# A change to a kernel

A Trainium2 kernel in Tile for eight cores. Each change is traced through the code before it is run; then its result is given, and at the end why.

## The inputs

From the reference program:

~~~python
D_MODEL = 1024
BATCH = 1
SEQ = 256
DEPTH = 1
DEC_BATCH = 1
DEC_SEQ = 1024
PAST_LEN = 128
N_META = 16
ATTN_WIDTH = D_MODEL // 2
POOL_WIDTH = D_MODEL // 2
MIX_WIDTH = ATTN_WIDTH + POOL_WIDTH
N_ATTN_HEADS = 4
ATTN_DV = ATTN_WIDTH // N_ATTN_HEADS
ATTN_DQK = ATTN_DV // 2
QK_COLS = N_ATTN_HEADS * 2 * ATTN_DQK
POOL_WINDOWS = (2, 4, 8, 16)
N_POOL_GROUPS = len(POOL_WINDOWS)
POOL_GROUP = POOL_WIDTH // N_POOL_GROUPS
IN_COLS = 2 * QK_COLS + ATTN_WIDTH + POOL_WIDTH
D_FF = 2816
N_BUCKETS = 32
MAX_DISTANCE = 128
Q_BLOCK = 128
EPS = 1e-6
kernel_name = "hymba_diffattn_pool_macaron_encoder"
_drawn_inputs = setup_float32
def setup_float32(seed: int = 0) -> dict:
    key = jax.random.key(0)
    ks = jax.random.split(key, 32)
    f32 = jnp.float32
    def nrm(k, shape, scale):
        return jax.random.normal(k, shape, f32) * scale
    def gain(k, shape):
        return 1.0 + 0.02 * jax.random.normal(k, shape, f32)
    return {
        "x_prompt": nrm(ks[0], (BATCH, SEQ, D_MODEL), 1.0),
        "x_sample": nrm(ks[1], (DEC_BATCH, DEC_SEQ, D_MODEL), 1.0),
        "meta_tokens": nrm(ks[2], (N_META, D_MODEL), 1.0),
        "rel_bias_table": nrm(ks[3], (N_BUCKETS, N_ATTN_HEADS), 0.5),
        "norm_ffn1": gain(ks[4], (DEPTH, D_MODEL)),
        "ffn1_w_gate": nrm(ks[5], (DEPTH, D_MODEL, D_FF), D_MODEL ** -0.5),
        "ffn1_w_up": nrm(ks[6], (DEPTH, D_MODEL, D_FF), D_MODEL ** -0.5),
        "ffn1_w_down": nrm(ks[7], (DEPTH, D_FF, D_MODEL), D_FF ** -0.5),
        "norm_mix": gain(ks[8], (DEPTH, D_MODEL)),
        "w_in": nrm(ks[9], (DEPTH, D_MODEL, IN_COLS), D_MODEL ** -0.5),
        "lambda_q1": nrm(ks[10], (DEPTH, ATTN_DQK), 0.1),
        "lambda_k1": nrm(ks[11], (DEPTH, ATTN_DQK), 0.1),
        "lambda_q2": nrm(ks[12], (DEPTH, ATTN_DQK), 0.1),
        "lambda_k2": nrm(ks[13], (DEPTH, ATTN_DQK), 0.1),
        "subln_gain": gain(ks[14], (DEPTH, ATTN_DV)),
        "pool_w": nrm(ks[15], (DEPTH, N_POOL_GROUPS, POOL_GROUP, POOL_GROUP), POOL_GROUP ** -0.5),
        "pool_scale": 1.0 + 0.1 * jax.random.normal(ks[16], (DEPTH, POOL_WIDTH), f32),
        "w_out": nrm(ks[17], (DEPTH, MIX_WIDTH, D_MODEL), MIX_WIDTH ** -0.5),
        "norm_ffn2": gain(ks[18], (DEPTH, D_MODEL)),
        "ffn2_w_gate": nrm(ks[19], (DEPTH, D_MODEL, D_FF), D_MODEL ** -0.5),
        "ffn2_w_up": nrm(ks[20], (DEPTH, D_MODEL, D_FF), D_MODEL ** -0.5),
        "ffn2_w_down": nrm(ks[21], (DEPTH, D_FF, D_MODEL), D_FF ** -0.5),
        "norm_final": gain(ks[22], (D_MODEL,)),
    }
def setup_float32(seed=0):
    import zlib
    import numpy as np
    out = dict(_drawn_inputs(seed))
    spreads = {}
    factors = {'norm_ffn1': 5.617,
     'norm_mix': 2.991,
     'lambda_q1': 200.0,
     'subln_gain': 119.135,
     'norm_ffn2': 25.93,
     'norm_final': 22.502,
     'lambda_q2': 64.0,
     'lambda_k2': 33.496,
     'pool_scale': 7.147}
    for name, (base, spread) in spreads.items():
        noise = np.random.default_rng([zlib.crc32(name.encode()), seed]).standard_normal(out[name].shape)
        drawn = base * np.exp(spread * noise) if base else spread * noise
        out[name] = __import__('jax').numpy.asarray(drawn.astype(out[name].dtype))
    for name, factor in factors.items():
        out[name] = (out[name] * factor).astype(out[name].dtype)
    return out
def setup_inputs():
    return {k: jnp.asarray(v).astype(jnp.bfloat16) for k, v in setup_float32(0).items()}
~~~

## The kernel

This version passes the check below.

~~~python
import math
import numpy as np
import concourse.bass as bass
import concourse.tile as tile
from concourse import mybir
from concourse.replica_groups import get_hbm_peer
BF = mybir.dt.bfloat16
FH = mybir.dt.float16
F32 = mybir.dt.float32
AF = mybir.ActivationFunctionType
ALU = mybir.AluOpType
PSUM = bass.MemoryType.PSUM
CORES8 = ("core_a", "core_b", "hbm")
GROUPS = [list(range(8))]
EPS = 1e-6
LNEXP = "natural_log_exp_and_others"
SILU = "silu_and_others"
NR = 162
NQ = 160
NLINE = 2304
MSCALE = 2.0 ** -6
def input_shard_spec():
    return {
        "x_sample": (None, ("core_a", "core_b"), None),
        "x_prompt": (None, ("core_a", "core_b"), None),
        "meta_tokens": (("core_a", "core_b"), None),
        "ffn1_w_gate": (None, None, "hbm"),
        "ffn1_w_up": (None, None, "hbm"),
        "ffn1_w_down": (None, "hbm", None),
    }
def _bucket(rel):
    ret = np.where(rel > 0, 16, 0)
    n = np.abs(rel)
    nf = np.maximum(n, 1).astype(np.float32)
    large = 8 + (np.log(nf / np.float32(8)) / np.float32(math.log(16.0)) * np.float32(8)).astype(np.int32)
    large = np.minimum(large, 15)
    return ret + np.where(n < 8, n, large)
def _onehot():
    rel = np.arange(NLINE) - 1039
    b = _bucket(rel)
    return (b[None, :] == np.arange(32)[:, None]).astype(np.float32)
def _counts():
    out = np.zeros((8, 4, NQ), np.float32)
    for r in range(8):
        for g, w in enumerate((2, 4, 8, 16)):
            for base, n, length, lo in ((16 + 128 * r, 128, 1040, 0), (16 + 32 * r, 32, 272, 128)):
                pos = base + np.arange(n)
                c = np.clip(pos + w // 2, 0, length) - np.clip(pos - w // 2, 0, length)
                out[r, g, lo:lo + n] = 1.0 / c
    return out.reshape(8, 4 * NQ)
def kernel(tc, ins, outs):
    nc = tc.nc
    act, dve, pe, pool, sp = nc.scalar, nc.vector, nc.tensor, nc.gpsimd, nc.sync
    DOWN = 0.5 / MSCALE
    with tc.tile_pool(name="const", bufs=1) as cp, tc.tile_pool(name="gu", bufs=8) as gup, tc.tile_pool(
        name="dn", bufs=4
    ) as dnp, tc.tile_pool(name="work", bufs=1) as wk, tc.tile_pool(name="rot", bufs=2) as rot, tc.tile_pool(
        name="psO", bufs=2, space=PSUM
    ) as pO, tc.tile_pool(name="psS", bufs=2, space=PSUM) as pS, tc.tile_pool(name="psA", bufs=2, space=PSUM) as pA:
        def bank(pool_):
            return pool_.tile([128, 512], F32, name="bk", tag="t")
        def quads(pool_):
            return pool_.tile([128, 4, 128], F32, name="bk4", tag="t")
        def two():
            return pS.tile([128, 2, 512], F32, name="bk2", tag="t")
        ms_cm = tc.manual_schedule(engines={mybir.EngineType.PE, mybir.EngineType.DVE, mybir.EngineType.Activation, mybir.EngineType.Pool})
        ms_cm.__enter__()
        xs = wk.tile([128, 2, 1024], BF, name="xs", tag="hall")
        xp = wk.tile([68, 1024], BF, name="xp", tag="xp0")
        vecs = cp.tile([38, 128], BF, name="vecs")
        sp.dma_start(out=xs[:], in_=ins["x_sample"][0].rearrange("(s p) f -> p s f", s=2))
        act.dma_start(out=vecs[0:8, :], in_=ins["norm_ffn1"][0].rearrange("(k p) -> k p", p=128))
        for i, q in enumerate((act, pool)):
            sp.dma_start(out=xp[34 * i:34 * i + 32, :], in_=ins["x_prompt"][0][32 * i:32 * i + 32, :])
            q.dma_start(out=xp[34 * i + 32:34 * i + 34, :], in_=ins["meta_tokens"][2 * i:2 * i + 2, :])
        act.preload_act_table_set(LNEXP)
        def load_w(nm, c, n=256):
            t = gup.tile([128, 8, 256], BF, name="w", tag="w")
            ld = sp.dma_start(out=t[:, :, 0:n], in_=ins[nm][0].rearrange("(k p) f -> p k f", p=128)[:, :, c * 256:c * 256 + n])
            return t, ld
        def load_gu(pref, c, n=256):
            return [load_w(pref + nm, c, n) for nm in ("_w_gate", "_w_up")]
        def load_dn2(c):
            t = dnp.tile([128, 22, 256], BF, name="wd", tag="wd")
            ld = sp.dma_start(out=t[:], in_=ins["ffn2_w_down"][0].rearrange("(f p) d -> p f d", p=128)[:, :, c * 256:(c + 1) * 256])
            return t, ld
        gu1 = [load_gu("ffn1", c) for c in range(4)]
        idb = cp.tile([128, 128], BF, name="idb")
        pool.memset(idb[:], 1.0)
        pool.affine_select(out=idb[:], in_=idb[:], pattern=[[-1, 128]], compare_op=ALU.is_equal, fill=0.0, base=0, channel_multiplier=1)
        pid = pool.partition_id()
        par_p = pid % 2
        par_d = dve.partition_id() % 2
        idr = cp.tile([128, 128], FH, name="idr")
        pool.memset(idr[:], 1.0)
        pool.affine_select(out=idr[:], in_=idr[:], pattern=[[1, 128]], compare_op=ALU.is_equal, fill=0.0, base=-127, channel_multiplier=1)
        ones = cp.tile([128, 128], BF, name="ones")
        dve.memset(ones[:], 1.0)
        onef = cp.tile([1, 1], F32, name="onef")
        dve.memset(onef[:], 1.0)
        epsc = cp.tile([128, 1], F32, name="epsc")
        dve.memset(epsc[:], EPS)
        G1, G2, G3, G4, GS, GP = 0, 8, 16, 24, 32, 33
        oneh = nc.inline_tensor(_onehot().astype(np.float32), name="bucket_onehot")
        cnts = nc.inline_tensor(_counts(), name="pool_counts")
        tab = cp.tile([32, 4], BF, name="tab")
        pool.dma_start(out=tab[:], in_=ins["rel_bias_table"][:, :])
        oh = wk.tile([32, 1472], BF, name="oh", tag="recv")
        pool.dma_start(out=oh[:, 0:1168], in_=oneh[:, bass.ds(pid * (-128) + 896, 1168)])
        pool.dma_start(out=oh[:, 1168:1472], in_=oneh[:, bass.ds(pid * (-32) + 992, 304)])
        vec2 = cp.tile([30, 128], BF, name="vec2")
        o = 0
        for name, n in (("norm_mix", 8), ("norm_ffn2", 8), ("norm_final", 8), ("subln_gain", 1), ("pool_scale", 4)):
            src = ins[name][:] if len(ins[name].shape) == 1 else ins[name][0]
            pool.dma_start(out=vec2[o:o + n, :], in_=src.rearrange("(k p) -> k p", p=128))
            o += n
        lamv = cp.tile([128, 4, 64], BF, name="lamv")
        for i, nm in enumerate(("lambda_q1", "lambda_k1", "lambda_q2", "lambda_k2")):
            pool.dma_start(out=lamv[:, i, :], in_=ins[nm][:, :].to_broadcast([128, 64]))
        rc = cp.tile([128, 4, NQ], F32, name="rc")
        pool.dma_start(out=rc[:].rearrange("p g t -> p (g t)"), in_=cnts[bass.ds(pid, 1), :].to_broadcast([128, 4 * NQ]))
        pw = cp.tile([128, 4, 128], BF, name="pw")
        pool.dma_start(out=pw[:], in_=ins["pool_w"][0].rearrange("g c d -> c g d"))
        psc = cp.tile([128, 512], BF, name="psc")
        pool.dma_start(out=psc[:], in_=ins["pool_scale"][:, :].to_broadcast([128, 512]))
        pws = cp.tile([128, 4, 128], FH, name="pws")
        npws = wk.tile([128, 4, 128], FH, name="npws", tag="ptmp")
        gv = cp.tile([128, 38], F32, name="gv")
        gs8 = cp.tile([128, 1], F32, name="gs8")
        def rms_scale(pss, n, name, scaled=True):
            lg = wk.tile([128, n], F32, name="lg" + name, tag="rm")
            act.activation(lg[:], pss, AF.Ln, bias=epsc[:], scale=1.0 / 1024)
            rs = wk.tile([128, n], F32, name="rs" + name, tag="rs")
            ex = act.activation(rs[:], lg[:], AF.Exp, scale=-0.5)
            if not scaled:
                return rs, None, ex
            rm = wk.tile([128, n], F32, name="rm" + name, tag="rm")
            dve.tensor_scalar(out=rm[:], in0=rs[:], scalar1=MSCALE, scalar2=None, op0=ALU.mult)
            return rs, rm, ex
        def ffn_up(src, n, chunks, stats, emit_m, fp, ko=range(8), nf=22, ahead=lambda: None):
            f = 0
            scales = None
            last = None
            for (wg, wu), cols in chunks:
                for j in range(cols // 128):
                    ps = [bank((pO, pA)[f % 2])[:, 0:n] for _ in range(2)]
                    order = [(k, i) for k in ko for i in range(2)] if scales is None else [(k, i) for i in range(2) for k in ko]
                    for k, i in order:
                        pe.matmul(ps[i], lhsT=(wg, wu)[i][0][:, k, j * 128:(j + 1) * 128], rhs=src[:, k], start=k == ko[0], stop=k == ko[-1])
                    if scales is None:
                        scales = stats()
                    if f == nf - 1:
                        ahead()
                    t1 = fp.tile([128, n], F32, name="t1")
                    t2 = fp.tile([128, n], F32, name="t2")
                    sg = fp.tile([128, n], F32, name="sg")
                    dve.tensor_tensor(out=t1[:], in0=ps[0], in1=scales[0][:], op=ALU.mult)
                    last = act.activation(sg[:], t1[:], AF.Silu)
                    dve.tensor_tensor(out=t2[:], in0=ps[1], in1=scales[1][:], op=ALU.mult)
                    emit_m(f, t2, sg)
                    f += 1
            with tc.issue_after(last.ins):
                act.preload_act_table_set(LNEXP)
        N2 = 2 * NR
        xT = wk.tile([128, 8, 2, NR], BF, name="xT", tag="big0")
        xg = wk.tile([128, 8, N2], FH, name="xg", tag="big1")
        sqx = wk.tile([128, 8, N2], BF, name="sqx", tag="h1")
        m = wk.tile([128, 11, 2, NR], FH, name="m", tag="m")
        warm = bank(pO)
        for _ in range(36):
            pe.matmul(warm[:, 0:128], lhsT=ones[:], rhs=ones[:], start=True, stop=True)
        pv = warm[:, 128:256].bitcast(BF)
        pe.transpose(pv[:, 0:8], vecs[0:8, :], idb[0:8, 0:8])
        dve.tensor_copy(gv[:, 0:8], pv[:, 0:8])
        f1_cm = tc.tile_pool(name="f1", bufs=2)
        f1 = f1_cm.__enter__()
        if True:
            pts = []
            banks = [t.bitcast(BF) for t in (two()[:, 0, :], two()[:, 0, :], bank(pA)[:])]
            for k0, k1 in ((0, 3), (3, 6), (6, 8)):
                pt = banks[len(pts)][:, 0:6 * NR].rearrange("p (k s t) -> p k s t", k=3, s=2)
                for k in range(k0, k1):
                    for i in range(2):
                        pe.transpose(pt[:, k - k0, i, 0:128], xs[:, i, k * 128:(k + 1) * 128], idb[:])
                for k in range(k0, k1):
                    pe.transpose(pt[:, k - k0, :, 128:NR], xp[:, k * 128:(k + 1) * 128], idb[0:68, 0:68])
                for k in range(k0, k1):
                    dve.tensor_scalar(out=xg[:, k, :], in0=pt[:, k - k0].rearrange("p s t -> p (s t)"), scalar1=gv[:, G1 + k:G1 + k + 1], scalar2=None, op0=ALU.mult)
                act.activation(sqx[:, k0:k1, :], pt[:, 0:k1 - k0].rearrange("p k s t -> p k (s t)"), AF.Square)
                pts.append((pt, k0, k1))
            def stats1():
                pt, k0, k1 = pts.pop()
                act.activation(xT[:, k0:k1], pt[:, 0:k1 - k0], AF.Copy)
                pss = bank(pA)[:, 0:N2]
                for k in range(8):
                    pe.matmul(pss, lhsT=ones[:], rhs=sqx[:, k, :], start=k == 0, stop=k == 7)
                rs, rm, ex = rms_scale(pss, N2, "1")
                act.preload_act_table_set(SILU)
                return rs, rm
            def side_vecs():
                pv2 = two()[:, 0, :].bitcast(BF)
                pe.transpose(pv2[:, 0:29], vec2[0:29, :], idb[0:29, 0:29])
                dve.tensor_copy(gv[:, 8:37], pv2[:, 0:29])
                dve.tensor_scalar(out=gs8[:], in0=gv[:, GS:GS + 1], scalar1=0.8, scalar2=None, op0=ALU.mult)
            lsb = wk.tile([4, 1472], BF, name="lsb", tag="hall")
            lineS = nc.dram_tensor("bias_line_s", [4, 1168], BF)
            lineP = nc.dram_tensor("bias_line_p", [4, 304], BF)
            def side_line():
                for i in range(0, 1472, 1024):
                    n = min(1024, 1472 - i)
                    pl = two()
                    for j in range(0, n, 512):
                        nn = min(512, n - j)
                        pe.matmul(pl[0:4, j // 512, 0:nn], lhsT=tab[:], rhs=oh[:, i + j:i + j + nn], start=True, stop=True)
                    dve.tensor_copy(lsb[:, i:i + n], pl[0:4].rearrange("p b j -> p (b j)")[:, 0:n])
                pool.dma_start(out=lineS[:, :], in_=lsb[:, 0:1168])
                pool.dma_start(out=lineP[:, :], in_=lsb[:, 1168:1472])
            Wr = cp.tile([128, 4, 1040], BF, name="Wr")
            Wpr = cp.tile([128, 272], BF, name="Wpr")
            coef = cp.tile([128, 2], F32, name="coef")
            epso = cp.tile([128, 1], F32, name="epso")
            def lambda_work():
                lp = cp.tile([128, 2, 64], F32, name="lp")
                lsum = cp.tile([128, 2], F32, name="lsum")
                lam = cp.tile([128, 3], F32, name="lam")
                dve.tensor_tensor(out=lp[:], in0=lamv[:, 0::2, :], in1=lamv[:, 1::2, :], op=ALU.mult)
                dve.tensor_reduce(out=lsum[:], in_=lp[:], axis=mybir.AxisListType.X, op=ALU.add)
                le = cp.tile([128, 2], F32, name="le")
                act.activation(le[:], lsum[:], AF.Exp)
                dve.scalar_tensor_tensor(out=lam[:, 0:1], in0=le[:, 0:1], scalar=0.2, in1=le[:, 1:2], op0=ALU.add, op1=ALU.subtract)
                act.activation(lam[:, 2:3], lam[:, 0:1], AF.Abs)
                dve.tensor_scalar(out=lam[:, 1:2], in0=lam[:, 2:3], scalar1=1.0, scalar2=None, op0=ALU.add)
                dve.reciprocal(out=coef[:, 0:1], in_=lam[:, 1:2])
                dve.scalar_tensor_tensor(out=coef[:, 1:2], in0=lam[:, 0:1], scalar=-1.0, in1=coef[:, 0:1], op0=ALU.mult, op1=ALU.mult)
                dve.tensor_tensor(out=pws[:], in0=pw[:], in1=psc[:].rearrange("p (g d) -> p g d", g=4), op=ALU.mult)
                dve.tensor_scalar(out=npws[:], in0=pws[:], scalar1=-1.0, scalar2=None, op0=ALU.mult)
                dve.scalar_tensor_tensor(out=epso[:], in0=coef[:, 0:1], scalar=EPS, in1=coef[:, 0:1], op0=ALU.mult, op1=ALU.mult)
            dn1, dn2 = [], []
            win, wvp = {}, []
            def load_wvp(i):
                t = dnp.tile([128, 8, 512], BF, name="wvp", tag="wd")
                wvp.append(t)
                return sp.dma_start(out=t[:], in_=ins["w_in"][0].rearrange("(k p) f -> p k f", p=128)[:, :, i * 512:(i + 1) * 512])
            def chunks1():
                for c in range(6):
                    if c < 4:
                        yield gu1[c], 256
                    else:
                        yield gu1[c], 256 if c < 5 else 128
                    if c == 0:
                        for pt, k0, k1 in pts:
                            act.activation(xT[:, k0:k1], pt[:, 0:k1 - k0], AF.Copy)
                        for i in range(2):
                            t = dnp.tile([128, 11, 512], BF, name="wd1", tag="wd")
                            sp.dma_start(out=t[:], in_=ins["ffn1_w_down"][0].rearrange("(f p) d -> p f d", p=128)[:, :, i * 512:(i + 1) * 512])
                            dn1.append(t)
                        gu1.append(load_gu("ffn1", 4))
                    if c == 2:
                        side_vecs()
                    if c == 3:
                        side_line()
                    if c == 1:
                        gu1.append(load_gu("ffn1", 5, 128))
                    if c >= 2:
                        for i in {2: (2, 3), 3: (0, 1)}.get(c, ()):
                            win[i] = load_w("w_in", i)[0]
                        if c == 4:
                            load_wvp(2)
            def emit_m1(f, t2, sg):
                for i, off in ((0, par_d * NR), (1, NR - par_d * NR)):
                    dve.tensor_tensor(out=m[:, f, i, :], in0=t2[:, bass.ds(off, NR)], in1=sg[:, bass.ds(off, NR)], op=ALU.mult)
            begun = []
            def down(ps, d, i, fs):
                for f in fs:
                    pe.matmul(ps, lhsT=dn1[d // 4][:, f, d % 4 * 128:d % 4 * 128 + 128], rhs=m[:, f, i, :], start=f == 0, stop=f == 10)
            def ahead1():
                for d in range(2):
                    begun.append(bank(pA)[:, 0:NR])
                    down(begun[d], d, 1, range(10))
            ffn_up(xg, N2, chunks1(), stats1, emit_m1, f1, nf=11, ahead=ahead1)
        f1_cm.__exit__(None, None, None)
        h1 = wk.tile([128, 8, NR], F32, name="h1", tag="h1")
        ug = wk.tile([128, 8, NR], FH, name="ug", tag="ug")
        xch = wk.tile([128, 8, NR], F32, name="xch", tag="xch")
        recv = wk.tile([128, 8, NR], F32, name="recv", tag="recv")
        r2 = wk.tile([128, 8, NR], F32, name="r2", tag="h2")
        with tc.collective(replica_groups=GROUPS, shared_outs=[recv[:]], sems=4, alternate_barrier_sems=True) as cc:
            for d in range(8):
                ps = bank((pA, pO)[d % 2])[:, 0:NR] if d > 1 else begun[d]
                down(ps, d, 1, range(11) if d > 1 else (10,))
                xc = act.activation(xch[:, d, :], ps, AF.Copy, scale=DOWN)
                if d == 3:
                    xcp = xc
                    lambda_work()
            for arm in tc.SwitchCoreId([mybir.EngineType.Pool], n=128):
                peer = get_hbm_peer(arm.pa)
                for i in range(4):
                    cc.remote_dma(
                        recv[:, 2 * i:2 * i + 2, :], xch[:, 2 * i:2 * i + 2, :], remote_sem=cc.sems[i],
                        pid=peer.peer_pid, routing_id=peer.peer_routing_id, dma_engine_mask=peer.peer_dma_mask,
                    )
            for i in range(4):
                cc.wait_inc(cc.sems[i], 16, acquire=[recv[:, 2 * i:2 * i + 2, :]])
        radds = []
        for i in range(4):
            sl = slice(2 * i, 2 * i + 2)
            radds.append(pool.tensor_tensor(out=r2[:, sl, :], in0=recv[:, sl, :], in1=xT[:, sl, bass.ds(par_p, 1), :].squeeze(2), op=ALU.add))
        pss = bank(pA)[:, 0:NR]
        sqs = []
        sqh = wk.tile([128, 8, NR], BF, name="sqh", tag="xch2")
        def sum_squares(d):
            pe.matmul(pss, lhsT=ones[:], rhs=sqs[d], start=d == 0, stop=d == 7)
        for d in range(8):
            ps = bank((pO, pA)[d % 2])[:, 0:NR]
            down(ps, d, 0, range(11))
            dve.scalar_tensor_tensor(out=h1[:, d, :], in0=ps, scalar=DOWN, in1=r2[:, d, :], op0=ALU.mult, op1=ALU.add)
            dve.tensor_scalar(out=ug[:, d, :], in0=h1[:, d, :], scalar1=gv[:, G2 + d:G2 + d + 1], scalar2=None, op0=ALU.mult)
            sq = sqh[:, d, :]
            act.activation(sq, h1[:, d, :], AF.Square)
            sqs.append(sq)
            if d >= 2:
                sum_squares(d - 2)
        def hold(ld, ins_):
            tc.add_manual_dep(ld.ins, ins_.ins.name, mybir.DependencyInfo(mybir.DependencyClass.Sync, mybir.DependencyReason.DATA), reason="prefetch behind the exchange")
        hold(sp.dma_start(out=Wr[:], in_=bass.AP(lineS, 0, [[1, 128], [1168, 4], [1, 1040]])), xcp)
        for b in range(4):
            hold(sp.dma_start(out=Wpr[32 * b:32 * b + 32, :], in_=bass.AP(lineP, (3 - b) * 304, [[1, 32], [1, 272]])), xcp)
        hold(load_wvp(3), xc)
        def load_wo(j):
            t = dnp.tile([128, 8, 512], BF, name="wo", tag="wd")
            wo.append(t)
            return sp.dma_start(out=t[:], in_=ins["w_out"][0].rearrange("(k p) f -> p k f", p=128)[:, :, j * 512:(j + 1) * 512])
        wo, gu2 = [], []
        def prefetch(c, after):
            gu2.append(load_gu("ffn2", c))
            for _, ld in gu2[c]:
                hold(ld, after)
        prefetch(0, xc)
        hold(load_wo(0), xc)
        kT = [wk.tile([128, 2, 128], FH, name=f"kT{i}") for i in range(2)]
        kpT = wk.tile([128, 4, 34], FH, name="kpT")
        qT = wk.tile([128, 4, NQ], FH, name="qT")
        vsp = wk.tile([128, 2, 512], FH, name="vsp", tag="xp0")
        vs, vp = vsp[:, 0, :], vsp[0:34, 1, :]
        pT = wk.tile([128, 4, NR], FH, name="pT")
        hsrc = wk.tile([128, 4, 34], FH, name="hsrc")
        kall = wk.tile([128, 2, 8, 2, 128], FH, name="kall", tag="big0")
        kpall = wk.tile([128, 8, 4, 34], FH, name="kpall", tag="m")
        vall = wk.tile([128, 8, 512], FH, name="vall", tag="big1")
        vpt = wk.tile([128, 2, 512], FH, name="vpt", tag="xp1")
        vma = wk.tile([16, 512], FH, name="vma")
        hall = wk.tile([128, 10, 4, 34], FH, name="hall", tag="hall")
        dve.memset(hall[:, 9], 0.0)
        cx_cm = tc.collective(replica_groups=GROUPS, shared_outs=[kall[:], kpall[:], vall[:], vpt[:], vma[:], hall[:, 1:9]], sems=8)
        cx = cx_cm.__enter__()
        def gather(i, dst, src, pat):
            cx.remote_dma_broadcast_einops(dst, src, remote_sem=cx.sems[i], repeat=pat)
            cx.wait_inc(cx.sems[i], 16, acquire=[dst])
        def proj(ps, i, n):
            for k in range(8):
                pe.matmul(ps, lhsT=win[i // 2][:, k, i % 2 * 128:i % 2 * 128 + 128], rhs=ug[:, k, 0:n], start=k == 0, stop=k == 7)
        kb = [two() for _ in range(2)]
        ph = [kb[h // 2][:, h % 2, 0:NR] for h in range(4)]
        for k in range(7):
            for h in range(4):
                pe.matmul(ph[h], lhsT=win[2 + h // 2][:, k, h % 2 * 128:h % 2 * 128 + 128], rhs=ug[:, k, :], start=k == 0, stop=False)
            if k in (1, 3):
                sum_squares(6 + k // 2)
        rs2, _, _ = rms_scale(pss, NR, "2", False)
        for h in range(4):
            pe.matmul(ph[h], lhsT=win[2 + h // 2][:, 7, h % 2 * 128:h % 2 * 128 + 128], rhs=ug[:, 7, :], start=False, stop=True)
        for i in range(2):
            dve.tensor_tensor(out=kpT[:, 2 * i:2 * i + 2, :], in0=kb[i][:, :, 128:NR], in1=rs2[:, 128:NR].unsqueeze(1).to_broadcast([128, 2, 34]), op=ALU.mult)
        gather(0, kpall[:], kpT[:], "R p h t -> S p R h t")
        for i in range(2):
            dve.tensor_tensor(out=kT[i][:], in0=kb[i][:, :, 0:128], in1=rs2[:, 0:128].unsqueeze(1).to_broadcast([128, 2, 128]), op=ALU.mult)
            gather(1 + i, kall[:, i], kT[i][:], "R p h t -> S p R h t")
        pc = bank(pA)
        rsc = wk.tile([128, 2], F32, name="rsc")
        for h in range(4):
            pk = bank(pO)
            proj(pk[:, 0:NQ], h, NQ)
            dve.scalar_tensor_tensor(out=qT[:, h, ::-1], in0=pk[:, 0:NQ], scalar=0.125, in1=rs2[:, 0:NQ], op0=ALU.mult, op1=ALU.mult)
            if h == 0:
                pe.matmul(pc[:, 0:1], lhsT=rs2[0:1, 0:128], rhs=onef[:], start=True, stop=True)
                pe.matmul(pc[0:34, 1:2], lhsT=rs2[0:1, 128:NR], rhs=onef[:], start=True, stop=True)
                rcp = dve.tensor_copy(rsc[:, 0:1], pc[:, 0:1])
                dve.tensor_copy(rsc[0:34, 1:2], pc[0:34, 1:2])
        hold(load_wo(1), rcp)
        def project_v(n, c0):
            pvv = bank(pA)
            for k in range(8):
                pe.matmul(pvv[0:n, :], lhsT=ug[:, k, c0:c0 + n], rhs=wvp[0][:, k, :], start=k == 0, stop=k == 7)
            return pvv
        def send_v(i, pvv):
            t, n = ((vs, 128), (vp, 34))[i]
            done = act.activation(t[0:n, :], pvv[0:n, :], AF.Copy, scale=rsc[0:n, i:i + 1])
            if i == 0:
                gather(6, vall[:], vs, "R p f -> S p R f")
                prefetch(1, done)
                return
            for j in range(2):
                gather(3 + j, vpt[:, j, :], vp[16 * j:16 * j + 16, :], "R p f -> S (R p) f")
            gather(5, vma[:], vp[32:34, :], "R p f -> S (R p) f")
        mix = wk.tile([128, 8, NQ], FH, name="mix")
        pooled = wk.tile([128, 4, NQ], FH, name="pooled")
        h2 = wk.tile([128, 8, NQ], F32, name="h2", tag="h2")
        xg2 = wk.tile([128, 8, NQ], FH, name="xg2", tag="ug")
        sq2 = wk.tile([128, 8, NQ], BF, name="sq2", tag="xch2")
        gated = []
        with tc.tile_pool(name="att", bufs=2) as at:
            Lm = at.tile([128, 2, 4, 16], F32, name="Lm", bufs=1)
            mmin = at.tile([128, 2, 4], F32, name="mmin", bufs=1)
            class Item:
                def __init__(self, h):
                    self.h, self.P, self.S = h, [None, None], [None, None]
                    self.s = at.tile([128, 2], F32, name="s")
                    self.n = 2 if h == 1 else 1
                def mm(self, cs=range(2)):
                    if self.h is None:
                        S = two()
                        self.S = [S, S]
                        for c in range(2):
                            r = slice(64 * c, 64 * c + 64)
                            for h in range(4):
                                b = 32 * (3 - h)
                                pe.matmul(S[b:b + 32, c, 16:272].rearrange("p (r j) -> p r j", r=8), lhsT=qT[r, h, 0:32], rhs=kpall[r, :, h, 0:32], start=True, stop=True, tile_position=(64 * c, b))
                                pe.matmul(S[b:b + 32, c, 0:16], lhsT=qT[r, h, 0:32], rhs=kpall[r, :, h, 32:34], start=True, stop=True, tile_position=(64 * c, b))
                        for h in range(4):
                            for c in range(2):
                                r = slice(64 * c, 64 * c + 64)
                                pe.matmul(S[:, c, 288 + 16 * h:304 + 16 * h], lhsT=qT[r, h, 32:160], rhs=kpall[r, :, h, 32:34], start=True, stop=True)
                        return
                    for c in cs:
                        r = slice(64 * c, 64 * c + 64)
                        self.S[c] = two()
                        for b in range(2):
                            pe.matmul(self.S[c][:, b, :].rearrange("p (r j) -> p r j", r=4), lhsT=qT[r, self.h, 32:160], rhs=kall[r, self.h // 2, 4 * b:4 * b + 4, self.h % 2, :], start=True, stop=True)
                def soft(self, c):
                    S, h = self.S[c], self.h
                    L = at.tile([128, 1040], F32, name="L")
                    mm = at.tile([128, 2], F32, name="mm")
                    self.P[c] = at.tile([128, 1040], FH, name=f"P{c}")
                    if h is None:
                        if c == 0:
                            for i in range(2):
                                dve.scalar_tensor_tensor(out=Lm[:, i], in0=S[:, i, 288:352].rearrange("p (h j) -> p h j", h=4), scalar=-1.0, in1=Wr[:, :, 0:16], op0=ALU.mult, op1=ALU.subtract)
                            dve.tensor_reduce(out=mmin[:], in_=Lm[:], axis=mybir.AxisListType.X, op=ALU.min)
                        dve.tensor_tensor_reduce(out=L[:, 0:272], in0=S[:, c, 0:272], in1=Wpr[:], scale=-1.0, scalar=3.0e38, op0=ALU.add, op1=ALU.min, accum_out=mm[:, 0:1])
                        sc = at.tile([128, 2], F32, name="sc")
                        P = self.P[c]
                        act.activation(P[:, 0:256].rearrange("p (j r q) -> p r j q", j=2, r=8), L[:, 16:272].rearrange("p (r j q) -> p r j q", j=2, r=8), AF.Exp, bias=mm[:, 0:1], scale=-1.0, accum_out=sc[:, 0:1])
                        act.activation(P[:, 256:272], L[:, 0:16], AF.Exp, bias=mm[:, 0:1], scale=-1.0, accum_out=sc[:, 1:2])
                        self.sc = getattr(self, "sc", []) + [sc]
                        return
                    dve.tensor_copy(L[:, 0:16], Lm[:, c, h, :])
                    dve.tensor_tensor_reduce(out=L[:, 16:1040], in0=S[:].rearrange("p b j -> p (b j)"), in1=Wr[:, h, 16:1040], scale=-1.0, scalar=mmin[:, c, h:h + 1], op0=ALU.add, op1=ALU.min, accum_out=mm[:, 1:2])
                    act.activation(self.P[c][:], L[:], AF.Exp, bias=mm[:, 1:2], scale=-1.0, accum_out=self.s[:, c:c + 1])
                def diags(self):
                    if self.h is None:
                        for c in range(2):
                            dve.tensor_tensor(out=self.s[:, c:c + 1], in0=self.sc[c][:, 0:1], in1=self.sc[c][:, 1:2], op=ALU.add)
                    self.dg = []
                    al = at.tile([128, 2], F32, name="al")
                    dve.reciprocal(out=al[:], in_=self.s[:])
                    for c in range(2):
                        t = at.tile([128, 128], FH, name=f"dg{c}")
                        dve.tensor_scalar(out=t[:], in0=idr[:], scalar1=al[:, c:c + 1], scalar2=coef[:, c:c + 1], op0=ALU.mult, op1=ALU.mult)
                        self.dg.append(t)
                def turn(self, grp):
                    if grp == 0:
                        self.aT = at.tile([128, 9, 128], FH, name="aT") if self.h is not None else at.tile([128, 3, 128], FH, name="aTp", bufs=1)
                    groups = [[(0, 128), (128, 128), (256, 16)], [], []] if self.h is None else [
                        [(16 + 128 * i, 128) for i in range(4)], [(16 + 128 * i, 128) for i in range(4, 8)], [(0, 16)]]
                    bl = groups[grp]
                    if not bl:
                        return
                    b0 = 4 * grp
                    if grp == 2:
                        self.po = quads(pO)
                        pa = self.po[:, 2:3]
                    else:
                        pa = (getattr(self, "pa0", None) if grp == 0 else None) or quads(pA)
                    for i, (lo, n) in enumerate(bl):
                        for c in range(2):
                            pe.matmul(pa[0:n, i, :], lhsT=self.P[c][:, lo:lo + n], rhs=self.dg[c][:], start=c == 0, stop=c == 1)
                    full = sum(1 for _, n in bl if n == 128)
                    for i0, i1, n in ((0, full, 128), (full, len(bl), 16)):
                        if i1 > i0:
                            src, dst = pa[0:n, i0:i1, :], self.aT[0:n, b0 + i0:b0 + i1, :]
                            if grp == 1:
                                self.evac1 = lambda src=src, dst=dst: dve.tensor_copy(dst, src)
                            else:
                                act.activation(dst, src, AF.Copy)
                def values(self):
                    po = self.po
                    first = None
                    if self.h is None:
                        for h in range(4):
                            for j in range(2):
                                i = pe.matmul(po[:, 0, 32 * h:32 * h + 32], lhsT=vpt[:, j, h * 128:(h + 1) * 128], rhs=self.aT[:, j, 32 * h:32 * h + 32], start=j == 0, stop=False)
                                first = first or i
                            pe.matmul(po[:, 0, 32 * h:32 * h + 32], lhsT=vma[:, h * 128:(h + 1) * 128], rhs=self.aT[0:16, 2, 32 * h:32 * h + 32], start=False, stop=True)
                    else:
                        h = self.h
                        for b in range(8):
                            i = pe.matmul(po[:, 0, :], lhsT=vall[:, b, h * 128:(h + 1) * 128], rhs=self.aT[:, b, :], start=b == 0, stop=False)
                            first = first or i
                        pe.matmul(po[:, 0, :], lhsT=vma[:, h * 128:(h + 1) * 128], rhs=self.aT[0:16, 8, :], start=False, stop=True)
                    return first
                def keep(self, n):
                    self.pa0 = quads(pA)
                    for _ in range(n):
                        pe.matmul(self.pa0[:, 0, :], lhsT=ones[:], rhs=ones[:], start=True, stop=True)
                def square(self):
                    n = self.n
                    self.sq = at.tile([128, 2, 128], BF, name="sqo", bufs=1)
                    act.activation(self.sq[:, 0:n, :], self.po[:, 0:n, :], AF.Square)
                def norm(self):
                    n = self.n
                    pe.matmul(self.po[:, 2:2 + n, :], lhsT=ones[:], rhs=self.sq[:, 0:n, :], start=True, stop=True)
                def scale(self):
                    n = self.n
                    self.rs = at.tile([128, 2, 128], F32, name="rso", bufs=1)
                    act.activation(self.rs[:, 0:n, :], self.po[:, 2:2 + n, :], AF.Ln, bias=epso[:], scale=1.0 / 128)
                    act.activation(self.rs[:, 0:n, :], self.rs[:, 0:n, :], AF.Exp, scale=-0.5)
                def mixed(self):
                    po, rs = self.po, self.rs
                    dve.scalar_tensor_tensor(out=mix[:, self.h, 0:128], in0=po[:, 0, :], scalar=gs8[:], in1=rs[:, 0, :], op0=ALU.mult, op1=ALU.mult)
                    if self.n == 2:
                        a, b = (t.rearrange("p (h i) -> p h i", h=4) for t in (po[:, 1, :], rs[:, 1, :]))
                        dve.scalar_tensor_tensor(out=mix[:, 0:4, 128:160], in0=a, scalar=gs8[:], in1=b, op0=ALU.mult, op1=ALU.mult)
            pks = []
            def pool_projection(gs):
                if 0 in gs:
                    pks.append(bank(pO)[:, 0:3 * NR].rearrange("p (g t) -> p g t", g=3))
                else:
                    pks.append(bank(pA)[:, 0:NR].unsqueeze(1))
                for g in gs:
                    for k in range(8):
                        pe.matmul(pks[g // 3][:, g % 3, :], lhsT=wvp[1][:, k, g * 128:(g + 1) * 128], rhs=ug[:, k, :], start=k == 0, stop=k == 7)
            def pool_send():
                dve.tensor_tensor(out=pT[:, 0:3, :], in0=pks[0], in1=rs2[:].unsqueeze(1).to_broadcast([128, 3, NR]), op=ALU.mult)
                dve.tensor_tensor(out=pT[:, 3:4, :], in0=pks[1], in1=rs2[:].unsqueeze(1), op=ALU.mult)
                for a, b in ((0, 0), (8, 120), (16, 128), (24, 152)):
                    pool.tensor_copy(hsrc[:, :, a:a + 8], pT[:, :, b:b + 8])
                sent = pool.tensor_copy(hsrc[:, :, 32:34], pT[:, :, 160:162])
                gather(7, hall[:, 1:9], hsrc[:], "R p g t -> S p R g t")
                return sent
            def end_exchange():
                cx_cm.__exit__(None, None, None)
            def pool_branch():
                st = wk.tile([128, 4, 192], F32, name="st", tag="xch")
                pool.tensor_copy(st[:, :, 8:136], pT[:, :, 0:128])
                pool.tensor_copy(st[:, :, 152:184], pT[:, :, 128:160])
                pool.tensor_copy(hall[:, 0, :, 8:16].rearrange("p g (r m) -> p g r m", r=4), hall[:, 5:9, :, 32:34].rearrange("p r g m -> p g r m"))
                pool.tensor_copy(hall[:, 0, :, 24:32], hall[:, 0, :, 8:16])
                for a, d, b in ((0, 0, 8), (136, 2, 0), (144, 0, 24), (184, 2, 16)):
                    pool.tensor_copy(st[:, :, a:a + 8], hall[:, bass.ds(pid + d, 1), :, b:b + 8].squeeze(1))
                cs, width = st, 192
                for g, w in enumerate((2, 4, 8, 16)):
                    half = w // 2
                    nw = width - half
                    nx = wk.tile([128, 4, 192], F32, name=f"pl{g}", tag=("recv", "pl1")[g % 2])
                    pool.tensor_tensor(out=nx[:, g:4, 0:nw], in0=cs[:, g:4, 0:nw], in1=cs[:, g:4, half:half + nw], op=ALU.add)
                    cs, width = nx, nw
                    pool.tensor_tensor(out=pooled[:, g, 0:128], in0=nx[:, g, 8 - half:136 - half], in1=rc[:, g, 0:128], op=ALU.mult)
                    pool.tensor_tensor(out=pooled[:, g, 128:160], in0=nx[:, g, 152 - half:184 - half], in1=rc[:, g, 128:160], op=ALU.mult)
            def pool_mix(b):
                if True:
                    pg = quads(pA)
                    for i in range(2):
                        o = pg[:, 2 * i:2 * i + 2, :].rearrange("p a b -> p (a b)")[:, 0:NQ]
                        pe.matmul(o, lhsT=npws[:, 2 * b + i, :], rhs=pT[:, 2 * b + i, 0:NQ], start=True, stop=False)
                        pe.matmul(o, lhsT=pws[:, 2 * b + i, :], rhs=pooled[:, 2 * b + i, :], start=False, stop=True)
                    act.activation(mix[:, 4 + 2 * b:6 + 2 * b, :], pg[:].rearrange("p (i a) b -> p i (a b)", i=2)[:, :, 0:NQ], AF.Copy)
            acc = {}
            def w_out(ks, ds, first, last):
                for d in ds:
                    for k in ks:
                        pe.matmul(acc[d], lhsT=wo[d // 4][:, k, d % 4 * 128:d % 4 * 128 + 128], rhs=mix[:, k, :], start=first and k == ks[0], stop=last and k == ks[-1])
            def add(src, d, n, base):
                dve.tensor_tensor(out=h2[:, d:d + n, :], in0=src, in1=base[:, d:d + n, 0:NQ], op=ALU.add)
            items = [Item(None)] + [Item(h) for h in range(4)]
            items[0].mm()
            items[1].mm((0,))
            pvp = project_v(34, 128)
            items[0].soft(0)
            items[0].soft(1)
            send_v(1, pvp)
            items[1].mm((1,))
            items[1].soft(0)
            items[2].mm((0,))
            items[0].diags()
            pvs = project_v(128, 0)
            items[1].soft(1)
            send_v(0, pvs)
            items[2].mm((1,))
            items[0].turn(0)
            for i in range(1, 5):
                prev, cur = items[i - 1] if i > 1 else None, items[i]
                nxt = items[i + 1] if i < 4 else None
                if nxt:
                    nxt.soft(0)
                cur.diags()
                if i == 2:
                    sent = pool_send()
                    end_exchange()
                    pool_branch()
                    prefetch(2, sent)
                    for j in range(2):
                        dn2.append(load_dn2(j))
                        hold(dn2[j][1], sent)
                    prefetch(3, sent)
                    items[4].mm((0,))
                if prev:
                    prev.norm()
                if i == 4:
                    prev.scale()
                    prev.mixed()
                cur.turn(0)
                cur.turn(1)
                if 1 < i < 4:
                    prev.scale()
                cur.turn(2)
                if i == 1:
                    items[3].mm((0,))
                    pool_projection(range(3))
                if nxt:
                    nxt.soft(1)
                if i == 1:
                    items[3].mm((1,))
                    pool_projection((3,))
                if i == 2:
                    items[4].mm((1,))
                if i == 2:
                    items[0].po = cur.po[:, 1:2]
                    items[0].values()
                if i == 3:
                    nxt.keep(10)
                cur.evac1()
                if i == 4:
                    w_out((2,), range(4), False, False)
                    pool_mix(0)
                cur.values()
                cur.square()
                if i == 2:
                    nxt.keep(8)
                if 1 < i < 4:
                    prev.mixed()
                if i == 3:
                    accs = [two() for _ in range(2)]
                    acc.update({d: accs[d // 2][:, d % 2, 0:NQ] for d in range(4)})
                    w_out((0, 1), range(4), True, False)
            pool_mix(1)
            cur.norm()
            w_out((4, 5, 6, 7), range(4), False, False)
            cur.scale()
            cur.mixed()
            def finish(d, n=2, odd=pool):
                act.activation(xg2[:, d, :], h2[:, d, :], AF.Copy, scale=gv[:, G3 + d:G3 + d + 1])
                odd.tensor_scalar(out=xg2[:, d + 1, :], in0=h2[:, d + 1, :], scalar1=gv[:, G3 + d + 1:G3 + d + 2], scalar2=None, op0=ALU.mult)
                act.activation(sq2[:, d:d + n, :], h2[:, d:d + n, :], AF.Square)
            w_out((3,), range(4), False, True)
            late = bank(pO)
            acc.update({4: late[:, 0:NQ], 5: late[:, NQ:2 * NQ], 6: bank(pA)[:, 0:NQ], 7: bank(pA)[:, 0:NQ]})
            w_out((0, 1, 2, 4, 5, 6, 7, 3), (4, 5, 6, 7), True, True)
            for b in range(2):
                add(accs[b][:, :, 0:NQ], 2 * b, 2, h1)
                finish(2 * b)
            add(late[:, 0:2 * NQ].rearrange("p (b t) -> p b t", b=2), 4, 2, h1)
            finish(4, 2, dve)
            for d in (6, 7):
                add(acc[d].unsqueeze(1), d, 1, h1)
            finish(6, 2, dve)
        m2 = wk.tile([128, 22, NQ], FH, name="m2", tag="m")
        HG = NQ // 2
        with tc.tile_pool(name="fin", bufs=2) as fp:
            ys = [fp.tile([HG, 1026], BF, name=f"ys{g}", bufs=1) for g in range(2)]
            ya = [wk.tile([HG, 8, 1026], BF, name=f"ya{g}", tag=f"big{g}") for g in range(2)]
            cc_cm = tc.collective(replica_groups=GROUPS, shared_outs=[ya[0][:], ya[1][:]], sems=8)
            cc = cc_cm.__enter__()
            nb = 0
            extra = []
            def chunks2():
                for c in range(11):
                    if c == 0:
                        for nm in ("ffn2_w_gate", "ffn2_w_up"):
                            t = fp.tile([128, 8, 256], BF, name="w4" + nm, bufs=1)
                            extra.append((t, sp.dma_start(out=t[:], in_=ins[nm][0].rearrange("(k p) f -> p k f", p=128)[:, :, 1024:1280])))
                        gu2.append(extra)
                    elif c + 4 < 11:
                        gu2.append(load_gu("ffn2", c + 4))
                    if c in (7, 8):
                        dn2.append(load_dn2(c - 5))
                        hold(dn2[c - 5][1], m2s[2 * c - 2])
                    yield gu2[c], 256
            m2s = []
            def emit_m2(f, t2, sg):
                m2s.append(dve.tensor_tensor(out=m2[:, f, :], in0=t2[:], in1=sg[:], op=ALU.mult))
            def stats2():
                pss = two()[:, 0, 0:NQ]
                for n, d in enumerate(KORD):
                    pe.matmul(pss, lhsT=ones[:], rhs=sq2[:, d, :], start=n == 0, stop=n == 7)
                rs3, rm3, ex = rms_scale(pss, NQ, "3")
                act.preload_act_table_set(SILU)
                return rs3, rm3
            KORD = range(8)
            ffn_up(xg2, NQ, chunks2(), stats2, emit_m2, fp, KORD)
            def back(g, d, z, sq, ssn):
                nonlocal nb
                pt = tails[g][0:HG, 0, :].bitcast(BF)[:, d % 2 * 128:d % 2 * 128 + 128]
                pe.transpose(pt, z[:], idb[:])
                pe.matmul(ssn[0:HG, 0:1], lhsT=sq[:], rhs=ones[:, 0:1], start=d == 0, stop=d == 7)
                dve.tensor_copy(ys[g][:, 128 * d:128 * d + 128], pt)
                lo, hi = ({3: (0, 512), 5: (512, 768), 7: (768, 1026)}, {1: (0, 256), 3: (256, 512), 5: (512, 768), 6: (768, 896), 7: (896, 1026)})[g].get(d, (0, 0))
                if d == 7:
                    lg = rot.tile([HG, 1], F32, name="lgx")
                    act.activation(lg[:], ssn[0:HG, :], AF.Ln, bias=epsc[0:HG], scale=1.0 / 1024)
                    rs = rot.tile([HG, 1], F32, name="rsx")
                    act.activation(rs[:], lg[:], AF.Exp, scale=-0.5)
                    dve.tensor_copy(ys[g][:, 1024:1025], rs[:])
                    dve.tensor_tensor(out=ys[g][:, 1025:1026], in0=rs[:], in1=ys[g][:, 1024:1025], op=ALU.subtract)
                if hi:
                    cc.remote_dma_broadcast_einops(ya[g][:, :, lo:hi], ys[g][:, lo:hi], remote_sem=cc.sems[nb], repeat="R p f -> S p R f")
                    cc.wait_inc(cc.sems[nb], 16, acquire=[ya[g][:, :, lo:hi]])
                    nb += 1
            rsas, tails = {}, []
            def out_rows(g, pairs):
                t = ya[g]
                if g not in rsas:
                    rsas[g] = fp.tile([HG, 8], F32, name="rsa")
                    dve.tensor_tensor(out=rsas[g][:], in0=t[:, :, 1024], in1=t[:, :, 1025], op=ALU.add)
                rsa = rsas[g]
                os_ = outs[1][0].rearrange("(r p) f -> p r f", p=128)
                op_ = outs[0][0].rearrange("(r p) f -> p r f", p=32)
                for q in pairs:
                    for r in (2 * q, 2 * q + 1):
                        e = "VVVAVAVV"[r]
                        if e == "A":
                            act.activation(t[:, r, 0:1024], t[:, r, 0:1024], AF.Copy, scale=rsa[:, r:r + 1])
                        else:
                            (dve if e == "V" else pool).tensor_scalar(out=t[:, r, 0:1024], in0=t[:, r, 0:1024], scalar1=rsa[:, r:r + 1], scalar2=None, op0=ALU.mult)
                    rr = slice(2 * q, 2 * q + 2)
                    if g == 1 and q == 0:
                        for r in (0, 1):
                            sp.dma_start(out=os_[80:128, r, :], in_=t[0:48, r, 0:1024])
                            sp.dma_start(out=op_[:, r, :], in_=t[48:80, r, 0:1024])
                    elif g == 0:
                        sp.dma_start(out=os_[0:80, rr, :], in_=t[:, rr, 0:1024])
                    else:
                        sp.dma_start(out=os_[80:128, rr, :], in_=t[0:48, rr, 0:1024])
                        sp.dma_start(out=op_[:, rr, :], in_=t[48:80, rr, 0:1024])
            pend = []
            for g in range(2):
                c0 = HG * g
                tails.append(two())
                ssn = tails[g][:, 1, 0:1]
                for d in range(8):
                    ps = bank((pO, pA)[d % 2])
                    for f in range(22):
                        pe.matmul(ps[:, 0:HG], lhsT=dn2[d // 2][0][:, f, d % 2 * 128:d % 2 * 128 + 128], rhs=m2[:, f, c0:c0 + HG], start=f == 0, stop=f == 21)
                    h3 = fp.tile([128, HG], F32, name="h3", bufs=4)
                    dve.scalar_tensor_tensor(out=h3[:], in0=ps[:, 0:HG], scalar=DOWN, in1=h2[:, d, c0:c0 + HG], op0=ALU.mult, op1=ALU.add)
                    sq = fp.tile([128, HG], BF, name="sqf", bufs=4)
                    act.activation(sq[:], h3[:], AF.Square)
                    z = fp.tile([128, HG], BF, name="z", bufs=4)
                    dve.tensor_scalar(out=z[:], in0=h3[:], scalar1=gv[:, G4 + d:G4 + d + 1], scalar2=None, op0=ALU.mult)
                    pend.append((g, d, z, sq, ssn))
                    if len(pend) > 1:
                        back(*pend.pop(0))
                    if g == 1 and d in (3, 4, 5):
                        out_rows(0, ((1, 2, 0)[d - 3],))
            back(*pend.pop(0))
            cc_cm.__exit__(None, None, None)
            out_rows(0, (3,))
            out_rows(1, range(4))
            ms_cm.__exit__(None, None, None)
~~~

## The check

Each version is built for the chip and then run in the instruction-level simulator with its race detector on. The run must end, and the outputs must be finite and agree with the reference within bounds. A version can fail by a data race, a semaphore race, a deadlock, NaN or inf, wrong values, a read of memory that it has not written, or a refusal by the build. The simulator fills memory that was never written with NaN and refuses most reads of bytes that still belong to an earlier tile. Tile gives a tile its slot at its first write; tiles of one tag take their slots in the order in which the code first writes them, while other ready work may be reordered; a deadlock over slots is found when the kernel is built.

## Change 1, to the kernel above

~~~diff
--- before.py
+++ after.py
@@ -143,7 +143,11 @@
             last = None
             for (wg, wu), cols in chunks:
                 for j in range(cols // 128):
-                    ps = [bank((pO, pA)[f % 2])[:, 0:n] for _ in range(2)]
+                    if nf == 22 and f % 3 == 2:
+                        wide = two()
+                        ps = [wide[:, i, 0:n] for i in range(2)]
+                    else:
+                        ps = [bank((pO, pA)[f % (3 if nf == 22 else 2)])[:, 0:n] for _ in range(2)]
                     order = [(k, i) for k in ko for i in range(2)] if scales is None else [(k, i) for i in range(2) for k in ko]
                     for k, i in order:
                         pe.matmul(ps[i], lhsT=(wg, wu)[i][0][:, k, j * 128:(j + 1) * 128], rhs=src[:, k], start=k == ko[0], stop=k == ko[-1])
@@ -717,30 +721,23 @@
                 if d == 7:
                     lg = rot.tile([HG, 1], F32, name="lgx")
                     act.activation(lg[:], ssn[0:HG, :], AF.Ln, bias=epsc[0:HG], scale=1.0 / 1024)
-                    rs = rot.tile([HG, 1], F32, name="rsx")
-                    act.activation(rs[:], lg[:], AF.Exp, scale=-0.5)
-                    dve.tensor_copy(ys[g][:, 1024:1025], rs[:])
-                    dve.tensor_tensor(out=ys[g][:, 1025:1026], in0=rs[:], in1=ys[g][:, 1024:1025], op=ALU.subtract)
+                    act.activation(ys[g][:, 1024:1026].bitcast(F32), lg[:], AF.Exp, scale=-0.5)
                 if hi:
-                    cc.remote_dma_broadcast_einops(ya[g][:, :, lo:hi], ys[g][:, lo:hi], remote_sem=cc.sems[nb], repeat="R p f -> S p R f")
+                    cc.remote_dma_broadcast_einops(ya[g][:, :, lo:hi].bitcast(F32), ys[g][:, lo:hi].bitcast(F32), remote_sem=cc.sems[nb], repeat="R p f -> S p R f")
                     cc.wait_inc(cc.sems[nb], 16, acquire=[ya[g][:, :, lo:hi]])
                     nb += 1
-            rsas, tails = {}, []
+            tails = []
             def out_rows(g, pairs):
                 t = ya[g]
-                if g not in rsas:
-                    rsas[g] = fp.tile([HG, 8], F32, name="rsa")
-                    dve.tensor_tensor(out=rsas[g][:], in0=t[:, :, 1024], in1=t[:, :, 1025], op=ALU.add)
-                rsa = rsas[g]
                 os_ = outs[1][0].rearrange("(r p) f -> p r f", p=128)
                 op_ = outs[0][0].rearrange("(r p) f -> p r f", p=32)
                 for q in pairs:
                     for r in (2 * q, 2 * q + 1):
                         e = "VVVAVAVV"[r]
                         if e == "A":
-                            act.activation(t[:, r, 0:1024], t[:, r, 0:1024], AF.Copy, scale=rsa[:, r:r + 1])
+                            act.activation(t[:, r, 0:1024], t[:, r, 0:1024], AF.Copy, scale=t[:, r, 1024:1026].bitcast(F32))
                         else:
-                            (dve if e == "V" else pool).tensor_scalar(out=t[:, r, 0:1024], in0=t[:, r, 0:1024], scalar1=rsa[:, r:r + 1], scalar2=None, op0=ALU.mult)
+                            (dve if e == "V" else pool).tensor_scalar(out=t[:, r, 0:1024], in0=t[:, r, 0:1024], scalar1=t[:, r, 1024:1026].bitcast(F32), scalar2=None, op0=ALU.mult)
                     rr = slice(2 * q, 2 * q + 2)
                     if g == 1 and q == 0:
                         for r in (0, 1):
~~~

### Trace

1. The diff, hunk by hunk.
 - Hunk 1, `ffn_up`: with `nf == 22` (the second FFN only, since `ffn_up` for the first passes `nf=11`), the PSUM rotation becomes pO, pA, pS. The pS turn takes one two-bank tile `wide` of tag "t".
 - Hunk 2, `back`: the tile `rsx`, a copy and a subtract are removed. ACT writes Exp as one F32 into columns 1024:1026 of `ys[g]`. Source and destination of the broadcast are viewed as F32; the `wait_inc` acquire stays BF.
 - Hunk 3, `out_rows`: the tile `rsa` and its DVE add are removed. The per-row scale is `t[:, r, 1024:1026].bitcast(F32)`.

2. PSUM space. pO has 2 banks, pA 2 and pS 2 tiles of 2 banks: 8 in all, as before. `wide[:, i, 0:160]` is 640 bytes at the start of its own 2 KiB bank, so the gate and up groups never share a bank. Each group's `start` clears only its own bank's bits; the Trainium skill's PSUM page gives the zero region as the bank containing the output.

3. Could slots of pS deadlock? Before `ffn_up` the live pS tiles are `accs[0]` and `accs[1]`, last read by `add(accs[b]...)` on DVE, which is written before the second FFN. The first writes after that run: `pss` of `stats2`, then f=2, 5, 8, 11, 14, 17, 20, then `tails[0]` and `tails[1]`.
 - `stats2` runs after f=0's matmuls and takes one slot once its `accs` tile is read.
 - f=2 takes the other.
 - f=5 takes the slot of `pss`, whose last reader is the Ln in `rms_scale`, emitted at f=0.
 - A middle trip, f=11, needs f=5's tile, whose DVE readers t1 and t2 stand at f=5.
 - f=20 needs f=14's. `tails[0]` needs f=17's and `tails[1]` needs f=20's.
 Every release precedes its waiter in written order, and each engine follows that order under `manual_schedule`. No cycle appears.

4. pO and pA. f=0 takes both pO banks after `late` and item 4's `po`; f=1 takes both pA banks after `acc[6]` and `acc[7]`. Those are the same as before. f=3 needs f=0's pO banks, read by DVE at f=0; f=4 needs f=1's pA banks. The last trip, f=21, has 21 % 3 = 0 and lands on pO; f=19 is on pA. The down stage's `bank((pO, pA)[d % 2])` follows, with no tile left live. Closed.

5. Can PE and DVE meet in a bank of `wide`? For f=2 `scales` is set, so the order is all k for i=0, then all k for i=1. DVE may read bank 0 for t1 while PE fills bank 1: different banks, which the PSUM page permits. If the dependency tracking treats the tile as a whole, DVE waits longer, which costs only time. The data dependences themselves are inside one tile and are ordered by Tile.

6. Does anything else depend on the rotation? t1, t2 and sg have two buffers each and the same order. `hold(dn2[c - 5][1], m2s[2 * c - 2])` at c=7 asks for index 12 of a list that holds 14; untouched.

7. The new ACT write. `ys[g]` is [80, 1026] BF, 2052 bytes a row. Columns 1024:1026 start at byte 2048, a multiple of 4, with two adjacent bf16, so the F32 view is [80, 1] and the row is 513 words. The SBUF page requires an F32 start at a multiple of 4, which holds given a padded tile base. ACT writes SBUF in F32: legal. `lg` is written by the Ln just above it.

8. Is every sent byte written first? g=0 sends 0:512 at d=3, 512:768 at d=5, 768:1026 at d=7. The copy of column block d precedes the send in `back`, and the Exp precedes the d=7 send. g=1 sends 768:896 at d=6 after copies 0 to 6, and 896:1026 at d=7, which is 65 words. All of the bounds 0, 256, 512, 768, 896, 1026 are even, so every F32 view is whole. The send now has an ACT writer and a DVE writer as predecessors; before, all bytes came from DVE. The tile's access history covers both, provided views of one tile are tracked by its bytes.

9. Does the F32 view of bf16 pairs produce NaN? Little-endian pairs put the second bf16 in the high half, so its exponent becomes the word's exponent; finite bf16 gives finite F32. Both sides are F32, so there is no cast and the bits are moved. The first exchange already uses `remote_dma` on F32 tiles; whether `remote_dma_broadcast_einops` does anything particular by dtype is not shown.

10. Destination and semaphores. `ya[g]` is [80, 8, 1026]; row r starts at 2052·r bytes, a multiple of 4, so the three-dimensional view halves the last stride to 1 and the middle to 513. Sends number 3 + 5 = 8 on eight semaphores, one each, each waited at 16. `acquire=[ya[g][:, :, lo:hi]]` names the same bytes as the F32 destination. Counts are unchanged.

11. The readers. The scale at 1024:1026 is covered by the acquire of 768:1026 (g=0) or 896:1026 (g=1). Row data 0:1024 is covered by all acquires of its g. The removed `rsa` add was no fence for others: each row instruction already depended on the last acquire through its data columns. In place, `t[:, r, 0:1024]` is overwritten while the scalar lies past it, so no operand overlaps. DVE and ACT take F32 [80, 1] pointers, as `rsc` and `gv` do; offset 2052·r + 2048 is aligned. Both start at partition 0, so no two-quadrant case arises.

12. Could ACT or DVE now stall in a cycle? `out_rows(0, ...)` first runs at g=1, d=3. The g=0 send of d=7 is popped at g=1, d=0, earlier on every core. Waiting for the other cores' sends depends on nothing after `out_rows`. `out_rows(1, ...)` comes after the last `back`. No cycle.

13. Values. Previously the scale was rebuilt as bf16 high plus bf16 residual; now the full F32 value crosses. That is at least as exact. Neither `rsx` nor `rsa` has a remaining reader: all former uses in the diff are replaced.

14. Weighing. No fault was found. The riskiest new access is the mixed-dtype view: DVE writes BF, the broadcast moves F32, and row instructions read BF data beside an F32 scale. It closes on even offsets and strides, and on `wait_inc(cc.sems[nb], 16, acquire=[ya[g][:, :, lo:hi]])` covering exactly the bytes landed. The remaining doubt is builder handling of the bitcast broadcast, which no printed line decides. The version is expected to pass.

Verdict before the run: it passes the check (chance of passing: 85 in 100).

### Result

The version passed the check.

## Why change 1 passed

A near version produced NaN or inf:

~~~text
concourse.bass_interp.WorkerFailure: Worker process crashed during simulation: 5 (exit code 1)
Worker 5 raised bass_rust.NonfiniteError: ys1_2106 has 1 nan elements, 0.009615384615384616%
~~~

From that version to this one:

~~~diff
--- before.py
+++ after.py
@@ -724,5 +724,5 @@
                     act.activation(ys[g][:, 1024:1026].bitcast(F32), lg[:], AF.Exp, scale=-0.5)
                 if hi:
-                    cc.remote_dma_broadcast_einops(ya[g][:, :, lo:hi], ys[g][:, lo:hi], remote_sem=cc.sems[nb], repeat="R p f -> S p R f")
+                    cc.remote_dma_broadcast_einops(ya[g][:, :, lo:hi].bitcast(F32), ys[g][:, lo:hi].bitcast(F32), remote_sem=cc.sems[nb], repeat="R p f -> S p R f")
                     cc.wait_inc(cc.sems[nb], 16, acquire=[ya[g][:, :, lo:hi]])
                     nb += 1
~~~

The riskiest place is the tail of `ys[g]`. ACT now writes one F32 scale into `ys[g][:, 1024:1026].bitcast(F32)`, so two bf16 columns hold the halves of a word, not two numbers. The high half is a plausible bf16; the low half is arbitrary mantissa bits, and it is a bf16 NaN when its exponent bits are all ones and its own mantissa is nonzero.

The near version broadcast `ys[g][:, lo:hi]` as BF and stopped with `ys1_2106 has 1 nan elements, 0.009615384615384616%`. That is 1 in 10400 = 80 × 130, exactly the g=1 send of columns 896:1026 viewed as bf16. So the reader is that broadcast, the only line that differs. The message and the repair together give the rule: an operand is tested for finiteness in the dtype of its view.

The passing line uses `ys[g][:, lo:hi].bitcast(F32)`. The scale is then one finite word, and each pair of ordinary bf16 data takes its exponent from a finite high half, so it is finite too. Readers take only `t[:, r, 0:1024]` as BF and the scale again through `.bitcast(F32)`. All bounds are even, so no word is split. The same bits move either way, so harm on a chip from the BF view is unlikely; not run.

The trace in hindsight. The forecast was right, but the deciding reason is missing. Step 9 came nearest: it shows that bf16 pairs seen as F32 are finite, and never asks whether the F32 scale's low half seen as bf16 is. Step 14 closes the view on even offsets and the acquire, which leaves out that danger.

Step 1 is false in "Hunk 3": the diff has two hunks, and the `out_rows` edit is in the second. Step 10 is false in "halves the last stride to 1": it was 1 already; the row stride falls, 1026 to 513. The slot order, eight sends, 65 words and m2s count of 14 recount correctly. The result settles steps 9 and 14's doubt over a bitcast broadcast for the simulator. On step 8's proviso it shows only that no race was reported; tracking of whole tiles would pass as well.

To carry over. When a change packs an F32 value into bf16 columns, check that every instruction that reads those columns, transfers included, uses an F32 view, and that the neighbouring bf16 pairs are finite in that view.
